# A change to a kernel

A Trainium2 kernel in raw Bass. Each change is traced through the code before it is run; then its result is given, and at the end why.

## The inputs

From the reference program:

~~~python
D_MODEL = 1024
BATCH = 1
SEQ = 256
DEPTH = 2
N_A_LAYERS = DEPTH // 2
N_B_LAYERS = DEPTH - N_A_LAYERS
PLE_DIM = 256
SSM_DIM = D_MODEL
SSM_GROUP_DIM = 16
SSM_GROUPS = SSM_DIM // SSM_GROUP_DIM
SSM_STATE = 64
SSM_CHUNK = 128
N_HEADS = 8
HEAD_DIM = 64
Q_BLOCK = 128
REL_BUCKETS = 32
REL_MAX_EXACT = REL_BUCKETS // 2
REL_MAX_DIST = 128
D_FF = 2816
CONV_WIDTH = 3
NEG_INF = -1e30
EPS = 1e-6
A_HEADS = 8
A_KV_HEADS = 2
A_WIDTH = A_HEADS * HEAD_DIM
A_KV_WIDTH = A_KV_HEADS * HEAD_DIM
IDX_HEADS = 4
IDX_DIM = 64
IDX_SCALE = (IDX_HEADS * IDX_DIM) ** -0.5
TOPK_MAX = 256
POOL_WINDOWS = (2, 4, 8, 16)
POOL_GROUP = 128
POOL_WIDTH = POOL_GROUP * len(POOL_WINDOWS)
EVEN_MIX_WIDTH = A_WIDTH + POOL_WIDTH
EVEN_IN_COLS = A_WIDTH + 2 * A_KV_WIDTH + IDX_HEADS * IDX_DIM + IDX_DIM + IDX_HEADS + POOL_WIDTH
C_HEADS = 16
C_WIDTH = C_HEADS * HEAD_DIM
D_FF_2 = -(-8 * D_MODEL // (3 * 256)) * 256
N_EVEN = (DEPTH + 1) // 2
N_ODD = DEPTH // 2
def setup_inputs(seed=0):
    out = dict(first_inputs(seed))
    for name, value in second_inputs(seed + 1).items():
        if name != "x":
            out[name + "_2"] = value
    return out
def setup_inputs(seed=0):
    import zlib
    import numpy as np
    out = dict(_drawn_inputs(seed))
    spreads = {}
    factors = {'ssm_norm': 3.835,
     'ssm_lambda_re': 8.0,
     'lambda_q1': 3.418,
     'lambda_k1': 4.62,
     'lambda_q2': 2.94,
     'lambda_k2': 4.326,
     'ple_norm': 3.691,
     'ev_q_norm_g_2': 8.0,
     'ev_k_norm_g_2': 8.0}
    for name, (base, spread) in spreads.items():
        noise = np.random.default_rng([zlib.crc32(name.encode()), seed]).standard_normal(out[name].shape)
        drawn = base * np.exp(spread * noise) if base else spread * noise
        out[name] = __import__('jax').numpy.asarray(drawn.astype(out[name].dtype))
    for name, factor in factors.items():
        out[name] = (out[name] * factor).astype(out[name].dtype)
    return out
~~~

## The kernel

This version passes the check below. Parts that the changes do not touch are left out, as marked.

~~~python
import math
from contextlib import ExitStack
import numpy as np
import concourse.bass as bass
from concourse import mybir
P = 128
D = 1024
T = 256
KT = D // P
TT = T // P
FF = 2816
STEPS = FF // (2 * P)
GROUPS, GDIM, STATE = 64, 16, 64
PAIRS = GROUPS // 2
HEADS, HD = 8, 64
SEL = 64
STICKS = 16
# ... lines 18 to 24 left out
SPLIT = 3
STAGES = [("w_in", 4), ("glu", 8), ("ffn0", 3 * STEPS), ("ple0", 5), ("kvq", 12), ("wo", 4),
          ("ffn1", 3 * STEPS), ("ple1", 5), ("evin", 7), ("evout", 4), ("ffn2", 3 * STEPS),
          ("qkv", 12), ("out", 4), ("ffn3", 3 * STEPS)]
START, BANK, N_SLOTS, _u = {}, {}, 0, 0
for _name, _n in STAGES:
    START[_name], BANK[_name] = N_SLOTS, _u
    N_SLOTS += _n
    _u += {"ffn": 2 * STEPS, "ple": 4}.get(_name[:3], _n)
UNITS = ["ssm", "s5", "ffn0", "ple0", "kv", "q", "diff", "ffn1", "ple1", "even", "mixed", "ffn2",
         "odd", "stick", "ffn3"]
UNIT = {n: i for i, n in enumerate(UNITS)}
SET = dict(ssm=2, s5=1, ffn0=0, ple0=0, kv=1, q=0, diff=1, ffn1=0, ple1=0, even=1, mixed=1,
# ... lines 38 to 50 left out
        self.sem, self.n, self.i, self.per = sem, 0, None, 0
# ... lines 52 to 58 left out
class Counts:
# ... lines 60 to 65 left out
    def up(self, ins, name):
        c = self.of(name)
        c.n += 1
        ins.then_inc(c.sem, 1)
    def up_and_wait(self, ins, name):
        self.up(ins, name)
        self.eng.wait_ge(self.of(name).sem, self.of(name).value())
    def tell(self, name):
        c = self.of(name)
        c.n += 1
        self.eng.sem_inc(c.sem, 1)
    def wait(self, name, k=1):
        c = self.of(name)
        c.n += k
        self.eng.wait_ge(c.sem, c.value())
# ... lines 81 to 87 left out
def program(nc, a, out):
# ... lines 89 to 91 left out
    with ctx:
        def sb(name, shape, dt=f32):
            return ctx.enter_context(nc.sbuf_tensor(name, shape, dt))
        ring = sb("ring", [P, RING, 2048])
        w_hi = sb("w_hi", [P, SPLIT, 2048], f32r)
        w_lo = sb("w_lo", [P, SPLIT, 2048], f32r)
        x = sb("x", [P, KT, T])
        sq = sb("sq", [P, KT, T])
# ... lines 100 to 103 left out
        with nc.sbuf_tensor("mix_r", [P, MIX], f32r) as mix_r:
# ... lines 105 to 111 left out
        acc = ctx.enter_context(nc.psum_tensor("acc", [P, 4, 512], f32))
        up = [ctx.enter_context(nc.psum_tensor(f"up{i}", [P, 2, T], f32)) for i in range(2)]
        aux = [ctx.enter_context(nc.psum_tensor(f"aux{i}", [P, 512], f32)) for i in range(2)]
        eps, neg_lam, sub_g, lam_e = little[:, 0:1], little[:, 1:2], little[:, 2:3], little[:, 3:5]
# ... lines 116 to 122 left out
        def sem(name):
            if name not in sems:
                sems[name] = ctx.enter_context(nc.semaphore(name))
            return sems[name]
# ... lines 127 to 154 left out
        (d_k, d_q, d_v, d_bias, d_tmp, d_sq, d_l, d_a, d_at, d_st, d_half) = carve(
            (KT, T), (KT, T), (TT, D), (HEADS, T), (3, 2 * T), (2, 2 * T), (2, 2 * T), (2, T),
            (2, 2 * T), (64,), (P,))
        at = KT * T * 2 + TT * D + HEADS * T + 5 * 2 * T
        d_sq_r = mix_r[:, at:at + 4 * T].rearrange("p (a b) -> p a b", a=2)
        at += 2 * 2 * T + 2 * T + 2 * 2 * T + 64 + P
        d_half_r = mix_r[:, at:at + P]
        d_row = d_a.rearrange("p a b -> p (a b)")[0:HEADS, 0:384]
        d_oh = mix[0:33, 0:384 + HEADS]
        (e_v, e_k, e_q, e_pl, e_tmp, e_sq, e_l, e_a, e_at, e_mask, e_causal, e_w, e_rel, e_st, e_m8,
# ... lines 165 to 169 left out
        e_sq_r = mix_r[:, at:at + 4 * T].rearrange("p (a b) -> p a b", a=2)
        at += 2 * 2 * T
        e_half_r = mix_r[:, at:at + P]
        e_pb = e_tmp.rearrange("p a b -> p (a b)")[:, 0:4 * (16 + T)].rearrange("p (a b) -> p a b", a=4)
        (k_k, k_q, k_v, k_mask, k_tri, k_z, k_t, k_b, k_a, k_out) = carve(
            (KT, T), (KT, T), (TT, D), (384,), (P,), (4, 384), (2, 384), (2, 384), (2, 384), (2, T))
        b_hi, b_lo = (v[:, START["w_in"] + 2].rearrange("p (r m c) -> p r m c", r=2, m=KT) for v in (w_hi, w_lo))
# ... lines 177 to 182 left out
        def hi(name):
            return opnd[SET[name]][:, 0]
# ... lines 185 to 188 left out
        def _(sp):
# ... lines 190 to 195 left out
            turns = N_SLOTS // RING - 1
# ... lines 197 to 200 left out
            for s in range(RING * (turns + 1), N_SLOTS):
# ... lines 202 to 209 left out
        def _(pool):
            c = Counts(pool, sem)
            def low_part(s, k=0):
                c.wait("w_hi_ready")
                r, b = (s + k) % RING, (s + k) % SPLIT
# ... lines 215 to 218 left out
            for s in range(1, START["glu"]):
# ... lines 220 to 226 left out
            for k, (f0, f1, op) in enumerate([(fr, fi, ALU.subtract), (fi, fr, ALU.add)]):
                c.up(nc.gpsimd.tensor_tensor(s_c[:, k], cr, f0, ALU.mult), "pool_step")
                c.up_and_wait(nc.gpsimd.tensor_tensor(s_cf, ci, f1, ALU.mult), "pool_step")
                c.up_and_wait(nc.gpsimd.tensor_tensor(s_c[:, k], s_c[:, k], s_cf, op), "s5_c_ready")
            def sums(n):
# ... lines 232 to 234 left out
                c.up(nc.gpsimd.tensor_tensor(m[:, :, 0], m[:, :, 0], r[:, :, 1], ALU.add), "s5_sum")
# ... lines 236 to 254 left out
            for s in range(START["glu"] + 1, START["glu"] + SPLIT):
                low_part(s)
            def low_parts(first, end):
                turns = (end - first) // RING
                with pool.Fori(0, turns) as i:
                    c.enter(i, w_hi_ready=RING, w_ready=RING)
                    for k in range(RING):
                        low_part(first, k)
                    c.leave(turns)
                for s in range(first + turns * RING, end):
                    low_part(s)
            low_parts(START["glu"] + SPLIT, START["evout"] + SPLIT)
            c.wait("pool_in", 2)
            src, dst = e_u, e_pb
            for g in range(4):
                wdt = 2 ** g
                c.up_and_wait(nc.gpsimd.tensor_tensor(dst[:, g:, 16:], src[:, g:, 16:], src[:, g:, 16 - wdt:16 + T - wdt],
                                                      ALU.add), "pool_step")
                src, dst = dst, e_pa if g % 2 == 0 else e_pb
            pool.wait_ge(dma["causal"], 48)
            for g in range(4):
                c.up(nc.gpsimd.tensor_tensor(e_cnt[:, g], e_cnt[:, g], (e_pa if g % 2 else e_pb)[:, g, 16:], ALU.mult),
# ... lines 277 to 283 stand in the diff
            A = nc.scalar.activation
            ahead = [0]
            def high_part(s, i=None):
                dyn = 0 if i is None else i
                act.wait_ge(ring_full[s % RING], dyn * 16 + 16 * (s // RING + 1))
                if s >= SPLIT:
                    act.wait_ge(sem("mm_done"), dyn * RING + (s - SPLIT + 1))
                c.up(A(w_hi[:, s % SPLIT], ring[:, s % RING], ACT.Copy), "w_hi_ready")
            def high_parts_to(s):
                while ahead[0] <= min(s, N_SLOTS - 1):
                    high_part(ahead[0])
                    ahead[0] += 1
            def new_operand(name, squares=True):
                for m in range(KT):
                    if squares:
                        c.up(A(sq[:, m], x[:, m], ACT.Square), "sq_ready")
                    c.up(A(hi(name)[:, m], x[:, m], ACT.Copy, scale=gain(name, m)), "hi_ready")
            def from_psum(name, m, src, buf, scale=1.0):
# ... lines 302 to 304 left out
                c.up_and_wait(A(b, src, ACT.Copy, scale=scale), "act_step")
                c.up(A(hi(name)[:, m], b, ACT.Copy), "hi_ready")
            def rms(tokens=False):
                nc.scalar.preload_act_table_set("natural_log_exp_and_others")
                c.wait("ssq")
                c.up_and_wait(A(rstd[:], aux[1][:, 0:T], ACT.Ln, scale=1.0 / D, bias=eps), "act_step")
                c.up(A(rstd[:], rstd[:], ACT.Exp, scale=-0.5), "rstd")
                if tokens:
                    c.up_and_wait(A(tok[:, 2:4], aux[0][:, 0:2], ACT.Ln, scale=1.0 / D, bias=eps), "act_step")
                    c.up(A(tok[:, 2:4], tok[:, 2:4], ACT.Exp, scale=-0.5), "rstd_tok")
# ... lines 315 to 323 left out
            for m in range(KT):
                c.up(A(hi("ssm")[:, m], x[:, m], ACT.Copy, scale=gain("ssm", m)), "hi_ready")
            high_parts_to(1)
            for m in range(KT):
                c.up(A(sq[:, m], x[:, m], ACT.Square), "sq_ready")
# ... lines 329 to 334 left out
            c.up(A(w[:, 4], s_phi, ACT.Sin, scale=TWO_PI), "s5_sc")
            c.up(A(w[:, 5], s_phi, ACT.Sin, scale=TWO_PI / 2), "s5_sc")
            c.up(A(s_e[:, 2], w[:, 12], ACT.Sin, scale=TWO_PI), "s5_sc")
            c.up(A(w[:, 13], w[:, 12], ACT.Sin, scale=TWO_PI / 2), "s5_sc")
            def s5_tables(g):
                q = slice(8 * g, 8 * g + 8)
                c.wait("s5_frac")
                c.up_and_wait(A(s_cs[:, q], s_sn[:, q], ACT.Sin, scale=TWO_PI / 2), "s5_sin")
                c.up(A(s_sn[:, q], s_sn[:, q], ACT.Sin, scale=TWO_PI), "s5_sin")
# ... lines 344 to 349 left out
            def u_high(m):
                act.wait_ge(sem("up_free"), m // 2 + 1)
                c.up(A(hi("s5")[:, m], sq[:, m], ACT.Copy), "u_hi")
# ... lines 353 to 358 left out
            c.up(A(b_hi, s_b, ACT.Copy), "b_hi")
            high_parts_to(START["glu"])
# ... lines 361 to 363 left out
            for m in range(KT):
                if m == KT - 2:
                    act.wait_ge(sem("s5_bu"), 2 * KT)
                    high_parts_to(START["glu"] + SPLIT - 1)
                c.wait("s5_ysum")
                c.up_and_wait(A(s_y[:, 1], s_y[:, 0], ACT.Gelu_apprx_tanh), "act_step")
                c.up(A(hi("s5")[:, m], s_y[:, 1], ACT.Copy), "hi_ready")
            def operand_tile(name, m):
                c.wait("x_ready")
                c.up(A(sq[:, m], x[:, m], ACT.Square), "sq_ready")
                c.up(A(hi(name)[:, m], x[:, m], ACT.Copy, scale=gain(name, m)), "hi_ready")
            for m in range(KT):
                s = START["glu"] + m
# ... lines 377 to 380 left out
            def ffn(l, end):
                S = START[f"ffn{l}"]
# ... lines 383 to 412 left out
            def pe_operand(l):
                act.wait_ge(dma[f"pe{l}"], 16)
                for k in range(2):
                    c.up(A(opnd[1][:, 0, 6 + k], f_pe[:, k], ACT.Copy), "pe_hi")
            def ple(l, ends):
                S = START[f"ple{l}"]
# ... lines 419 to 433 left out
            def head_norms(n, count, raw, sqb, sq_r, first, banks):
                if n < count:
                    if n >= 2:
                        act.wait_ge(sem("qk_ready"), first + n - 1)
                    c.wait("hn_raw")
                    c.up_and_wait(A(sqb[:, n % 2], raw[:, n % 3], ACT.Square), "act_step")
                    if n:
                        act.wait_ge(sem("hn_ssq"), first + n)
                    c.up(A(sq_r[:, 0], sqb[:, n % 2], ACT.Copy), "hn_sq")
                if 1 <= n <= count:
                    b = sqb[:, (n - 1) % 2]
# ... lines 445 to 447 left out
                    c.up_and_wait(A(b, banks[(n - 1) % 2], ACT.Ln, scale=1.0 / HD, bias=eps), "hn_ln")
                    c.up(A(b, b, ACT.Exp, scale=-0.5), "hn_rstd")
            def softmax_exp(n, lbuf, st):
                nk = P * (n % 2 + 1)
                c.wait("neg_max")
                b = n % 2
                for e in range(2):
                    L = lbuf[:, b].rearrange("p (c k) -> p c k", c=2)[:, e, 0:nk]
                    c.up(A(L, L, ACT.Exp, bias=st[:, 40 + 2 * b + e:41 + 2 * b + e],
                           accum_out=st[:, 44 + 2 * b + e:45 + 2 * b + e]), "exps")
            def attn_copy(n, at, per):
                nk = n % 2 + 1
                c.wait("at_ps")
                src = up[n % 2][:].rearrange("p a t -> p (a t)").rearrange("p (j k q) -> p j k q", j=per, k=4 // per)
                for j in range(per):
                    t = (n // 2) % 2
                    dst = at[:, per * t + j].rearrange("p (k q) -> p k q", k=2)[:, 0:nk, (n % 2) * P:(n % 2) * P + P]
                    c.up(A(dst, src[:, j, 0:nk], ACT.Copy), "at_sb")
# ... lines 466 to 469 left out
            S = START["kvq"]
# ... lines 471 to 477 left out
            act.dma_start(a["scratch"], d_row.unsqueeze(1).broadcast_to([HEADS, P, 384])).then_inc(dma["bias_w"], 16)
            act.wait_ge(dma["halves"], 16)
            c.up(A(d_half_r, d_half, ACT.Copy), "half_r")
            for n in range(8 + 1):
                high_parts_to(S + 4 + n + 2)
                if n == 4:
                    act.wait_ge(dma["bias_w"], 16)
# ... lines 485 to 508 stand in the diff
            ffn(1, "ple1")
            ple(1, ["even"])
            S = START["evin"]
            high_parts_to(S + 2)
            c.wait("mix_free")
            act.dma_start(e_half, a["halves"]).then_inc(dma["halves"], 16)
            act.dma_start(e_causal, a["causal"]).then_inc(dma["causal"], 16)
# ... lines 516 to 533 stand in the diff
                    from_psum("mixed", h, aux[h % 2][:, 0:T], e_out)
            for m in range(4):
                c.wait("pool_ps")
                from_psum("mixed", 4 + m, acc[:, m, 0:T], e_out, pcol("pscale", m, 1))
            residual("ffn2", START["evout"])
            ffn(2, "odd")
            S = START["qkv"]
            high_parts_to(S + 2)
            c.wait("mix_free")
            act.dma_start(k_mask, a["stickmask"]).then_inc(dma["stickmask"], 16)
            act.dma_start(k_tri, a["tri"]).then_inc(dma["stickmask"], 16)
            rms(True)
            for s in range(S, S + 12):
                high_parts_to(s + 2)
            high_parts_to(S + 14)
# ... lines 549 to 557 stand in the diff
                    h = n - 3
                    c.wait("log_a")
                    if h >= 2:
                        c.wait("stick_pv")
                    c.up(A(k_a[:, h % 2], k_z[:, h % 4], ACT.Exp), "a_sb")
                if n >= 6 and n % 2 == 0:
                    m = n // 2 - 3
                    act.wait_ge(sem("stick_pv"), 2 * m + 2)
                    from_psum("stick", m, aux[m % 2][:, 0:T], k_out)
            residual("ffn3", START["out"])
            ffn(3, None)
        @block.vector
        def _(dve):
            c = Counts(dve, sem)
            V = nc.vector
            def step(ins):
                c.up_and_wait(ins, "dve_step")
            def low_tile(name, m, squares=True):
                c.wait("hi_ready")
                c.up(V.scalar_tensor_tensor(lo(name)[:, m], x[:, m], gain(name, m), hi(name)[:, m].bitcast(f32),
# ... lines 578 to 580 left out
            def low_of(name, m, buf):
                c.wait("hi_ready")
                c.up(V.tensor_tensor(lo(name)[:, m], buf[:, m % 2], hi(name)[:, m].bitcast(f32), ALU.subtract),
                     "lo_ready")
            def add_square(m):
# ... lines 586 to 588 left out
                if m:
                    c.up(V.tensor_tensor(sq[:, 0], sq[:, 0], sq[:, m], ALU.add), "sq_sum")
            def over_rms(dst, u):
                c.up_and_wait(V.tensor_tensor(dst, up[u][:], rstd[:].unsqueeze(1).broadcast_to([P, 2, T]), ALU.mult),
# ... lines 593 to 596 left out
            def less_whole_turns(dst, src, tmp):
                step(V.tensor_scalar(tmp, src, ROUND, -ROUND, ALU.add, ALU.add))
                step(V.tensor_tensor(dst, src, tmp, ALU.subtract))
            dve.wait_ge(dma["s5_par"], 16)
            c.wait("dt")
            c.up_and_wait(V.tensor_tensor(w[:, 1], lr, w[:, 0], ALU.mult), "s5_mu")
# ... lines 603 to 607 left out
            c.tell("s5_turn")
            dve.wait_ge(dma["par"], 16)
            step(V.tensor_tensor(tok[:, 0:2], pcol("lam")[:, 0:2], pcol("lam")[:, 2:4], ALU.mult))
            c.up(V.tensor_scalar(sub_g, pcol("subln"), 1.0 - LAM_INIT, None, ALU.mult), "lam_prod")
            def s5_turns(g):
# ... lines 613 to 616 left out
                c.tell("s5_frac")
            def s5_cosines(g):
                q = slice(8 * g, 8 * g + 8)
                c.wait("s5_half")
                step(V.tensor_scalar(s_cs[:, q], s_cs[:, q], -2.0, 1.0, ALU.mult, ALU.add))
                c.tell("s5_tables")
            def s5_u_low(g):
                c.wait("u_hi", 2)
                q = slice(2 * g, 2 * g + 2)
                c.up(V.tensor_tensor(lo("s5")[:, q], sq[:, q], hi("s5")[:, q].bitcast(f32), ALU.subtract), "u_lo")
# ... lines 627 to 634 left out
            for h in (4, 2, 1):
                c.up_and_wait(V.tensor_tensor(sq[:, 0:h], sq[:, 0:h], sq[:, h:2 * h], ALU.add), "sq_sum")
# ... lines 637 to 639 left out
            step(V.tensor_scalar(neg_lam, neg_lam, -LAM_INIT, None, ALU.add))
            for s in range(4):
                if s == 0:
# ... lines 643 to 645 left out
                    step(V.tensor_scalar(w[:, 6], w[:, 6], -2.0, 1.0, ALU.mult, ALU.add))
                    step(V.tensor_tensor(w[:, 6], w[:, 6], s_mag, ALU.mult))
                    step(V.tensor_scalar(w[:, 6], w[:, 6], -1.0, None, ALU.add))
# ... lines 649 to 651 left out
                    step(V.tensor_tensor(w[:, 8], w[:, 8], w[:, 9], ALU.add))
# ... lines 653 to 655 left out
                    step(V.tensor_tensor(w[:, 9], w[:, 9], w[:, 10], ALU.add))
# ... lines 657 to 662 left out
                    step(V.tensor_scalar(s_e[:, 0], w[:, 13], -2.0, 1.0, ALU.mult, ALU.add))
                    step(V.tensor_scalar(s_e[:, 1], s_e[:, 2], -1.0, None, ALU.mult))
                    c.tell("s5_f")
# ... lines 666 to 669 left out
                dve.wait_ge(sem("mm_done"), START["w_in"] + s + 1)
                over_rms(sq[:, 2 * s:2 * s + 2], s % 2)
# ... lines 672 to 680 left out
            def s5_products(n):
# ... lines 682 to 686 left out
                bu = acc[:, 2 * (n % 2):2 * (n % 2) + 2].rearrange("p e (k t) -> p e k t", t=P)
                c.up(V.tensor_tensor(by_chunk(s_m[:, n % 3]), local(s_cs, n, 4), bu, ALU.mult), "s5_prod")
                c.up(V.tensor_tensor(by_chunk(s_m[:, 3]), local(s_sn, n, 4), bu, ALU.mult), "s5_prod")
            def s5_scans(n):
                z = s_m[:, n % 3]
                def scans(chunk):
                    q = slice(chunk * P, chunk * P + P)
                    for e in range(2):
                        r = s_mag[:, 2 * n + e:2 * n + e + 1].broadcast_to([P, P])
                        for k in range(2):
                            ins = V.tensor_tensor_scan(z[:, e, k, q], r, z[:, e, k, q],
                                                       s_init[:, e, k:k + 1] if chunk else 0.0, ALU.mult, ALU.add)
# ... lines 699 to 705 left out
                c.up(V.tensor_tensor(s_init[:, :, 0], s_t[:, 0, :, 0], s_t[:, 1, :, 1], ALU.add), "dve_step")
                step(V.tensor_tensor(s_init[:, :, 1], s_t[:, 0, :, 1], s_t[:, 1, :, 0], ALU.add))
                scans(1)
                c.tell("s5_scan")
# ... lines 710 to 716 left out
            def s5_output(m):
                dve.wait_ge(sem("s5_y"), 2 * m + 2)
                c.up_and_wait(V.scalar_tensor_tensor(s_y[:, 0], sq[:, m], pcol("dskip", m, 1), aux[m % 2][:, 0:T],
                                                     ALU.mult, ALU.add), "s5_ysum")
            def s5_low(m):
                c.wait("hi_ready")
                c.up(V.tensor_tensor(lo("s5")[:, m], s_y[:, 1], hi("s5")[:, m].bitcast(f32), ALU.subtract), "lo_ready")
# ... lines 724 to 739 left out
            s = START["glu"]
            c.wait("w_hi_ready", 4)
            c.up(V.tensor_tensor(w_lo[:, s % SPLIT], ring[:, s % RING], w_hi[:, s % SPLIT].bitcast(f32), ALU.subtract),
# ... lines 743 to 746 left out
            for m in range(KT):
                c.wait("gated")
                step(V.tensor_tensor(f_h[:, 0], up[m % 2][:, 0], f_gg[:, 0], ALU.mult))
                c.tell("up_free")
                c.up_and_wait(V.tensor_tensor(x[:, m], x[:, m], f_h[:, 0], ALU.add), "x_ready")
# ... lines 752 to 754 left out
            def ffn(l, end):
                S = START[f"ffn{l}"]
# ... lines 757 to 761 left out
                def tile(s, k, u, i, n, parity, part):
                    dve.wait_ge(sem("mm_done"), s + k + 1 if i is None else i * 6 + (s + k + 1))
                    us = f_u[:, 0:2, 2:258]
                    if conv:
                        over_rms(us, u)
                        for t in range(2):
# ... lines 768 to 774 left out
                            step(V.tensor_scalar(f_c[:, t], f_u[:, t, 2:258], w4[2], w4[3], ALU.mult, ALU.add))
                            step(V.scalar_tensor_tensor(f_c[:, t], f_u[:, t, 1:257], w4[1], f_c[:, t], ALU.mult, ALU.add))
                            ins = V.scalar_tensor_tensor(f_c[:, t], f_u[:, t, 0:256], w4[0], f_c[:, t], ALU.mult, ALU.add)
                            if t == 0:
                                c.up_and_wait(ins, "g_ready")
# ... lines 780 to 782 left out
                    else:
                        over_rms(us, u)
                        c.tell("g_ready")
# ... lines 786 to 790 left out
                    c.up_and_wait(V.tensor_tensor(hl, f_h[:, 0], hh.bitcast(f32), ALU.subtract), "h_ready")
# ... lines 792 to 803 left out
                for m in range(KT):
                    if m % 2 == 0:
                        c.wait("acc_bank") if m < KT - 2 else dve.wait_ge(sem("mm_done"), S + 33)
                    c.up_and_wait(V.tensor_tensor(x[:, m], x[:, m], acc[:, m // 2, (m % 2) * T:(m % 2) * T + T],
                                                  ALU.add), "x_ready")
# ... lines 809 to 817 left out
            def ple(l, ends):
                S = START[f"ple{l}"]
                u0 = BANK[f"ple{l}"]
                c.wait("rstd")
                for g in range(4):
                    b = 2 * (g % 2)
                    dve.wait_ge(sem("mm_done"), S + g + 2)
                    over_rms(f_u[:, b:b + 2, 2:258], (u0 + g) % 2)
                    c.tell("ple_u")
                    c.wait("gated")
                    step(V.tensor_tensor(f_c[:, b:b + 2], f_c[:, b:b + 2],
                                         acc[:, g].rearrange("p (a t) -> p a t", a=2), ALU.mult))
                    for e in range(2):
                        m = 2 * g + e
                        c.up_and_wait(V.tensor_tensor(x[:, m], x[:, m], f_c[:, b + e], ALU.add), "x_ready")
# ... lines 833 to 835 left out
                c.tell("mix_free")
# ... lines 837 to 839 left out
            def residual(name, S, u0):
                for g in range(4):
                    dve.wait_ge(sem("mm_done"), S + g + 1)
                    for e in range(2):
                        m = 2 * g + e
                        c.up_and_wait(V.tensor_tensor(x[:, m], x[:, m], up[(u0 + g) % 2][:, e], ALU.add), "x_ready")
                        if m:
                            low_tile(name, m - 1)
                    c.tell("up_free")
                low_tile(name, KT - 1)
            def values(s, u, dst, n):
# ... lines 851 to 862 stand in the diff
                nk = P * (n % 2 + 1)
                b = n % 2
                L = lbuf[:, b].rearrange("p (c k) -> p c k", c=2)[:, :, 0:nk]
                c.wait("scores")
                S2 = acc[:, 2 * b:2 * b + 2, 0:nk]
                c.up_and_wait(V.scalar_tensor_tensor(L, S2, HD ** -0.5, bias.unsqueeze(1).broadcast_to([P, 2, nk]),
                                                     ALU.mult, ALU.add), "scores_read")
                c.up(V.tensor_reduce(st[:, 40 + 2 * b:42 + 2 * b], L, AX.X, ALU.max, negate=True), "neg_max")
            def softmax_tail(n, lbuf, abuf, st, diff):
                nk = P * (n % 2 + 1)
                b = n % 2
                L = lbuf[:, b].rearrange("p (c k) -> p c k", c=2)[:, :, 0:nk]
# ... lines 875 to 879 left out
                if diff:
                    step(V.tensor_tensor(r[:, 1:2], r[:, 1:2], neg_lam, ALU.mult))
                    step(V.tensor_scalar(L[:, 1], L[:, 1], r[:, 1:2], None, ALU.mult))
                    c.up(V.scalar_tensor_tensor(abuf[:, b, 0:nk], L[:, 0], r[:, 0:1], L[:, 1], ALU.mult, ALU.add),
                         "probs")
                else:
                    ab = abuf[:, b].rearrange("p (c k) -> p c k", c=2)
                    step(V.tensor_scalar(ab[:, 0, 0:nk], L[:, 0], r[:, 0:1], None, ALU.mult))
                    c.up(V.tensor_scalar(ab[:, 1, 0:nk], L[:, 1], r[:, 1:2], None, ALU.mult), "probs")
# ... lines 889 to 892 left out
            S, u0 = START["kvq"], BANK["kvq"]
            c.wait("rstd_tok")
            for g in range(4):
                values(S + g, (u0 + g) % 2, d_v[:, :, g * 256:(g + 1) * 256], 256)
                c.tell("up_free")
                if g == 1:
                    c.wait("bias_ps")
                    c.up(V.tensor_copy(d_row, aux[0][0:HEADS, 0:384]), "bias_sb")
            c.wait("rstd")
            def diff_normed(n):
                c.wait("hn_rstd")
                dst = (d_k if n % 2 == 0 else d_q)[:, 2 * (n // 2):2 * (n // 2) + 2]
                c.up_and_wait(V.scalar_tensor_tensor(dst, d_tmp[:, n % 3].rearrange("p (a t) -> p a t", a=2),
                                                     pcol("qk", n % 2, 1),
                                                     d_sq[:, n % 2].rearrange("p (a t) -> p a t", a=2),
# ... lines 908 to 931 stand in the diff
                                                ALU.mult, ALU.subtract), "lo_ready")
            c.wait("at_ps", 2)
            residual("ffn1", START["wo"], BANK["wo"])
            pe_operand()
            ffn(1, "ple1")
            ple(1, ["even"])
            S, u0 = START["evin"], BANK["evin"]
            c.wait("rstd_tok")
            dve.wait_ge(sem("mm_done"), S + 1)
            for t in range(TT):
                step(V.tensor_scalar(e_v[:, t], up[u0 % 2][:, t, 0:P], tok[:, 2 + t:3 + t], None, ALU.mult))
                step(V.tensor_scalar(e_w[:, t], up[u0 % 2][:, t, P:P + 4], tok[:, 2 + t:3 + t], 1.0 / 16,
                                     ALU.mult, ALU.mult))
            c.tell("up_free")
            c.wait("rstd")
            def even_normed(n):
                c.wait("hn_rstd")
                src = e_tmp[:, n % 3].rearrange("p (a t) -> p a t", a=2)
                bc = e_sq[:, n % 2].rearrange("p (a t) -> p a t", a=2)
                if n == 0:
                    c.up_and_wait(V.scalar_tensor_tensor(e_k, src[:, 0], pcol("evqk", 0, 1), bc[:, 0],
                                                         ALU.mult, ALU.mult), "qk_ready")
                else:
                    c.up_and_wait(V.scalar_tensor_tensor(e_q[:, 2 * n - 2:2 * n], src, pcol("evqk", 1, 1), bc,
                                                         ALU.mult, ALU.mult), "qk_ready")
            def pooled_slot(g):
# ... lines 958 to 973 stand in the diff
                    step(V.max(e_m8, sc))
                    step(V.match_replace(sc, e_m8, sc, TAKEN))
                    if r in between:
                        between[r]()
# ... lines 978 to 994 stand in the diff
            for n in range(8 + 4):
                if n < 8:
                    softmax_head(n, e_l, e_st, e_mask[:, n % 2, 0:P * (n % 2 + 1)])
                if 1 <= n <= 8:
                    softmax_tail(n - 1, e_l, e_a, e_st, False)
                if n >= 7 and n % 2:
# ... lines 1001 to 1003 left out
            residual("ffn2", START["evout"], BANK["evout"])
            ffn(2, "odd")
            c.tell("mix_free")
            S, u0 = START["qkv"], BANK["qkv"]
            c.wait("rstd_tok")
            for g in range(4):
                values(S + g, (u0 + g) % 2, k_v[:, :, g * 256:(g + 1) * 256], 256)
                c.tell("up_free")
            c.wait("rstd")
            for n in range(8):
                dve.wait_ge(sem("mm_done"), S + 5 + n)
                dst = (k_k if n % 2 == 0 else k_q)[:, 2 * (n // 2):2 * (n // 2) + 2]
                over_rms(dst, (u0 + 4 + n) % 2)
                c.tell("stick_qk")
            dve.wait_ge(dma["stickmask"], 32)
            for n in range(STICKS + 3):
                if n < STICKS:
                    c.wait("z_ps")
                    if n >= 4:
                        c.wait("a_sb")
                    c.up(V.scalar_tensor_tensor(k_z[:, n % 4], acc[:, n % 2, 0:384], HD ** -0.5, k_mask,
                                                ALU.mult, ALU.add), "z_sb")
                if n >= 3:
                    h = n - 3
                    c.wait("remain")
                    c.up(V.tensor_tensor(k_z[:, h % 4], k_z[:, h % 4], acc[:, 2 + h % 2, 0:384], ALU.subtract),
                         "log_a")
# ... lines 1031 to 1037 stand in the diff
                    low_of("stick", (n - 7) // 2, k_out)
            low_of("stick", 6, k_out)
            low_of("stick", 7, k_out)
            residual("ffn3", START["out"], BANK["out"])
            ffn(3, None)
        @block.tensor
        def _(pe):
# ... lines 1045 to 1059 left out
            def up_slot(name, s, i=None, fresh=False, tiles=2):
                slot_ready(s, i)
                o = bank(i)
                b = s % SPLIT
                for k in range(KT):
                    if fresh:
                        c.wait("hi_ready")
                        c.wait("lo_ready")
                    for m in range(tiles):
                        w = slice((2 * k + m) * P, (2 * k + m + 1) * P)
                        ins = three(o[:, m], w_hi[:, b, w], w_lo[:, b, w], hi(name)[:, k], lo(name)[:, k],
                                    k == 0 and m == 0, k == KT - 1)
                c.up(ins, "mm_done")
            def token_slot(name, s, fresh=False):
                slot_ready(s)
                o = bank()
                b = s % SPLIT
                for k in range(KT):
                    if fresh:
                        c.wait("hi_ready")
                        c.wait("lo_ready")
                    for t in range(TT):
                        w = slice(2 * k * P, (2 * k + 2) * P)
                        q = slice(t * P, (t + 1) * P)
                        ins = three(o[:, t], hi(name)[:, k, q], lo(name)[:, k, q], w_hi[:, b, w], w_lo[:, b, w],
                                    k == 0 and t == 0, k == KT - 1)
                c.up(ins, "mm_done")
            def down_slot(s, ops, first, last, i=None, each=False, added=None):
                slot_ready(s, i)
                b = s % SPLIT
                for m in range(KT):
                    if added is not None and m % 2 == 0:
                        pe.wait_ge(sem("x_ready"), added + m + 2)
                    for k in range(2):
                        w = slice((8 * k + m) * P, (8 * k + m + 1) * P)
                        ins = three(acc[:, m // 2, (m % 2) * T:(m % 2) * T + T], w_hi[:, b, w], w_lo[:, b, w],
# ... lines 1096 to 1100 left out
            def rms(tokens=False, adds=KT - 1):
                c.wait("sq_sum", adds)
                ins = MM(aux[1][:, 0:T], ones, sq[:, 0], start=True, stop=True)
                if tokens:
                    for t in range(TT):
                        ins = MM(aux[0][:, t:t + 1], sq[:, 0, t * P:(t + 1) * P], ones[:, 0:1], start=True, stop=True)
# ... lines 1107 to 1110 left out
            S = START["w_in"]
# ... lines 1112 to 1118 left out
            def s5_in(n):
# ... lines 1120 to 1124 left out
                for e in range(2):
                    r = slice(32 * (2 * b + e), 32 * (2 * b + e) + 32)
                    for k in range(2):
                        ins = three(acc[:, 2 * b + e, k * T:(k + 1) * T], b_hi[r, k, m], b_lo[r, k, m],
                                    hi("s5")[r, m], lo("s5")[r, m], True, True)
# ... lines 1130 to 1156 left out
            S = START["glu"]
            for m in range(KT):
                up_slot("s5", S + m, fresh=(m == 0))
            def ffn(l, name):
                S = START[f"ffn{l}"]
# ... lines 1162 to 1184 left out
            def ple(l):
                S = START[f"ple{l}"]
# ... lines 1187 to 1194 left out
            def head_stats(n, sq_r, half_r, banks):
# ... lines 1196 to 1199 left out
                MM(banks[n % 2], half_r, sq_r[:, 0], start=True, stop=False, skip_group_check=True)
                c.up(MM(banks[n % 2], half_r, sq_r[:, 1], start=False, stop=True, skip_group_check=True), "hn_ssq")
            def transposes(n, abuf, per):
                nk = n % 2 + 1
# ... lines 1204 to 1206 left out
                for j in range(per):
                    for k in range(nk):
# ... lines 1209 to 1217 left out
            S = START["kvq"]
# ... lines 1219 to 1224 left out
            c.up(MM(aux[0][0:HEADS, 0:384], d_oh[:, 384:384 + HEADS], d_oh[:, 0:384], start=True, stop=True), "bias_ps")
            token_slot("kv", S + 2)
            token_slot("kv", S + 3)
            c.wait("hi_ready", 8)
            c.wait("lo_ready", 8)
            c.wait("half_r")
            for n in range(8 + 1):
                if n < 8:
                    up_slot("kv" if n % 2 == 0 else "q", S + 4 + n)
                if n >= 1:
                    head_stats(n - 1, d_sq_r, d_half_r, [acc[:, 0], acc[:, 1]])
            c.wait("hn_ln", 2)
            c.wait("qk_ready", 8)
            def diff_scores(n):
                h, qb = n // 2, n % 2
                if n >= 2:
                    c.wait("scores_read")
                for e in range(2):
                    r = slice(HD * e, HD * e + HD)
                    ins = MM(acc[:, 2 * (n % 2) + e, 0:P * (qb + 1)], d_q[r, h, qb * P:(qb + 1) * P],
                             d_k[r, h, 0:P * (qb + 1)], start=True, stop=True)
                c.up(ins, "scores")
            def diff_values(h):
                pe.wait_ge(sem("at_sb"), 2 * h + 2)
                if h >= 2:
# ... lines 1250 to 1266 stand in the diff
            assert used[0] == BANK["wo"]
            for g in range(4):
                up_slot("diff", S + g, fresh=(g == 0))
            ffn(1, "ffn1")
            ple(1)
            S = START["evin"]
            assert used[0] == BANK["evin"]
            token_slot("even", S, fresh=True)
            rms(True)
            banks = [aux[0][:], aux[1][:]]
            up_slot("even", S + 1)
            up_slot("even", S + 2)
# ... lines 1279 to 1285 stand in the diff
                             e_pl[r, 1 + h // 2, qb * P:(qb + 1) * P], e_pl[r, 0, 0:P * (qb + 1)],
                             start=True, stop=True)
                c.up(ins, "idx_ps")
            index_scores(0)
            up_slot("even", S + 3)
            index_scores(1)
            up_slot("even", S + 4)
            head_stats(1, e_sq_r, e_half_r, banks)
            up_slot("even", S + 5)
# ... lines 1295 to 1303 stand in the diff
                if n >= 2:
                    c.wait("scores_read")
                for e in range(2):
                    r = slice(HD * e, HD * e + HD)
                    ins = MM(acc[:, 2 * (n % 2) + e, 0:P * (qb + 1)], e_q[r, h, qb * P:(qb + 1) * P],
                             e_k[r, 0:P * (qb + 1)], start=True, stop=True)
                c.up(ins, "scores")
            at0 = 2 * HEADS
            for n in range(8 + 4):
# ... lines 1313 to 1316 left out
                if n >= 5 and n % 2:
                    h = (n - 5) // 2
                    pe.wait_ge(sem("at_sb"), at0 + 4 * (h + 1))
                    if h >= 2:
                        pe.wait_ge(sem("hi_ready"), KT * UNIT["mixed"] + h - 1)
                    for e in range(2):
                        o = aux[h % 2][HD * e:HD * e + HD]
                        at = e_at[:, 2 * (h % 2) + e]
# ... lines 1325 to 1329 left out
                if n == 9:
                    c.wait("scores_read", 2)
                    c.wait("pooled")
                    for m in range(4):
                        c.up(MM(acc[:, m, 0:T], e_pw[:, m], e_cnt[:, m], start=True, stop=True), "pool_ps")
            S = START["evout"]
            assert used[0] == BANK["evout"]
# ... lines 1337 to 1340 left out
            S = START["qkv"]
# ... lines 1342 to 1351 left out
            for n in range(STICKS + 4):
                if n < STICKS:
                    m, r = n // 2, slice(HD * (n % 2), HD * (n % 2) + HD)
                    if n >= 2:
                        c.wait("z_sb")
                    MM(acc[:, n % 2, 0:T], k_k[r, m, 0:P], k_q[r, m, 0:T], start=True, stop=True)
                    c.up(MM(acc[:, n % 2, T:T + P], k_k[r, m, P:T], k_q[r, m, P:T], start=True, stop=True), "z_ps")
                if 2 <= n < STICKS + 2:
                    h = n - 2
                    c.wait("brk")
                    if h >= 2:
                        c.wait("log_a")
                    o, b = acc[:, 2 + h % 2], k_b[:, h % 2]
# ... lines 1365 to 1368 left out
                if n >= 4:
# ... lines 1370 to 1372 left out
                    if h % 2 == 0 and m >= 2:
                        pe.wait_ge(sem("hi_ready"), KT * UNIT["stick"] + m - 1)
# ... lines 1375 to 1380 left out
            S = START["out"]
# ... lines 1382 to 1401 left out
def _stream(i):
# ... lines 1403 to 1430 left out
    assert len(s) == N_SLOTS
# ... lines 1432 to 1443 left out
def _layout(i):
# ... lines 1445 to 1476 left out
    wb = np.concatenate([i["rel_bias"], np.full((1, HEADS), NEG, f)])
# ... lines 1478 to 1488 left out
def kernel(**inputs):
# ... lines 1490 to 1495 left out
    scratch = nc.dram_tensor("bias_rows", (HEADS * P * 384,), f32, kind="Internal").ap()
    a["scratch"] = scratch.rearrange("(h p m) -> h p m", h=HEADS, p=P)
    a["scratch_toeplitz"] = bass.AP(tensor=scratch.tensor, offset=P - 1, ap=[[383, P], [P * 384, HEADS], [1, T]])
# ... lines 1499 to 1502 left out
~~~

## The check

Each version is built for the chip and then run in the instruction-level simulator with its race detector on. The run must end, and the outputs must be finite and agree with the reference within bounds. A version can fail by a data race, a semaphore race, a deadlock, NaN or inf, wrong values, a read of memory that it has not written, or a refusal by the build. The simulator fills memory that was never written with NaN and refuses most reads of bytes that still belong to an earlier tile. The race detector takes semaphore waits and drains, with what follows from them, as order. Queue order serves between TensorE's matmuls and transposes, except in the row-tile case below; on another engine it does not order a compute instruction's write after an earlier compute instruction's read, whatever the distance. It also counts as data races, when nothing orders them, two engines on one PSUM bank and 32-partition quadrant, reads included; two matmuls from different row tiles of one tiling mode into one bank and quadrant; and two Pool instructions in which different Q7 cores both read or both write the same 16 partitions, the cores being counted from each operand's start partition. A wait on an engine's compute instruction covers its earlier compute instructions. Most reads of SBUF or PSUM bytes last written under another tensor's name are refused, padding included.

## Change 1, to the kernel above

~~~diff
--- before.py
+++ after.py
@@ -277,7 +277,14 @@
                      "pool_step")
             pool.wait_ge(sem("pool_step"), c.of("pool_step").value())
             c.up(nc.gpsimd.tensor_tensor(e_cnt, e_cnt, e_u[:, :, 16:], ALU.subtract), "pooled")
-            low_parts(START["evout"] + SPLIT, N_SLOTS)
+            low_parts(START["evout"] + SPLIT, START["out"] + SPLIT)
+            for h in range(STICKS):
+                c.wait("z_sb")
+                if h >= 2:
+                    c.wait("brk")
+                c.up(nc.gpsimd.scalar_tensor_tensor(k_t[:, h % 2], k_z[:, h % 4], -1.0, k_z[:, h % 4], ALU.mult, ALU.max),
+                     "z_abs")
+            low_parts(START["out"] + SPLIT, N_SLOTS)
         @block.scalar
         def _(act):
             c = Counts(act, sem)
@@ -485,24 +492,26 @@
                     act.dma_start(d_bias, a["scratch_toeplitz"]).then_inc(dma["bias_r"], 16)
                 head_norms(n, 8, d_tmp, d_sq, d_sq_r, 0, [acc[:, 0], acc[:, 1]])
             high_parts_to(S + 14)
-            for n in range(2 * HEADS + 9):
-                if n < 2 * HEADS:
-                    softmax_exp(n, d_l, d_st)
-                if 3 <= n < 2 * HEADS + 3:
-                    attn_copy(n - 3, d_at, 1)
-                if n % 2 and 5 <= n < 2 * HEADS + 5:
-                    h = (n - 5) // 2
+            for n in range(2 * HEADS + 10):
+                if n % 2 and 7 <= n < 2 * HEADS + 7:
+                    h = (n - 7) // 2
                     c.wait("pv")
                     c.up(A(sq[:, h], aux[h % 2][:, 0:T], ACT.Copy), "o_raw")
                     c.up(A(d_q[:, h], aux[h % 2][:, 0:T], ACT.Square), "o_sq")
-                if n % 2 == 0 and 8 <= n < 2 * HEADS + 8:
-                    h = n // 2 - 4
+                if n % 2 and 9 <= n < 2 * HEADS + 9:
+                    h = (n - 9) // 2
                     c.wait("o_ssq")
                     c.up_and_wait(A(d_q[:, h], aux[h % 2][:, T:2 * T], ACT.Ln, scale=1.0 / P, bias=eps), "o_ln")
                     c.up(A(d_q[:, h], d_q[:, h], ACT.Exp, scale=-0.5), "o_rstd")
-                if n % 2 == 0 and n >= 10:
+                if n % 2 and n >= 11:
                     c.wait("o_norm")
-                    c.up(A(hi("diff")[:, n // 2 - 5], sq[:, n // 2 - 5], ACT.Copy, scale=sub_g), "hi_ready")
+                    c.up(A(hi("diff")[:, (n - 11) // 2], sq[:, (n - 11) // 2], ACT.Copy, scale=sub_g), "hi_ready")
+                if 3 <= n < 2 * HEADS + 3:
+                    attn_copy(n - 3, d_at, 1)
+                if n < 2 * HEADS:
+                    softmax_exp(n, d_l, d_st)
+            c.wait("o_norm")
+            c.up(A(hi("diff")[:, HEADS - 1], sq[:, HEADS - 1], ACT.Copy, scale=sub_g), "hi_ready")
             residual("ffn1", START["wo"])
             act.dma_start(f_pe[:, 0:2], a["p1"]).then_inc(dma["pe1"], 16)
             pe_operand(1)
@@ -516,18 +525,23 @@
             act.dma_start(e_cnt, a["count"]).then_inc(dma["causal"], 16)
             act.dma_start(e_pw, a["pool_w"]).then_inc(dma["causal"], 16)
             rms(True)
+            e_relu = e_at.rearrange("p a b -> p (a b)").rearrange("p (q h k) -> p q h k", q=2, h=4)
             for n in range(3 + 1):
                 high_parts_to(S + (3, 5, 6, 8)[n])
+                if n in (1, 2):
+                    nk = P * n
+                    c.wait("idx_ps")
+                    c.up(A(e_relu[:, n - 1, :, 0:nk], acc[:, 0:4, 0:nk], ACT.Relu), "idx_relu")
                 if n == 0:
                     act.wait_ge(dma["halves"], 32)
                     c.up(A(e_half_r, e_half, ACT.Copy), "half_r")
                 head_norms(n, 3, e_tmp, e_sq, e_sq_r, 8, [aux[0][:], aux[1][:]])
             high_parts_to(S + 9)
             for n in range(8 + 5):
+                if 3 <= n < 11:
+                    attn_copy(n - 3, e_at, 2)
                 if n < 8:
                     softmax_exp(n, e_l, e_st)
-                if 3 <= n < 11:
-                    attn_copy(n - 3, e_at, 2)
                 if n >= 6 and n % 2 == 0:
                     c.wait("pv")
                     h = n // 2 - 3
@@ -549,9 +563,8 @@
             nc.scalar.preload_act_table_set("natural_log_exp_and_others")
             for n in range(STICKS + 5):
                 if n < STICKS:
-                    c.wait("z_sb")
+                    c.wait("z_abs")
                     t = k_t[:, n % 2]
-                    c.up_and_wait(A(t, k_z[:, n % 4], ACT.Abs), "act_step")
                     c.up_and_wait(A(t, t, ACT.Exp, scale=-1.0), "act_step")
                     c.up(A(t, t, ACT.Ln, bias=1.0), "log1p")
                 if 3 <= n < STICKS + 3:
@@ -851,12 +864,11 @@
                 dve.wait_ge(sem("mm_done"), s + 1)
                 for t in range(TT):
                     step(V.tensor_scalar(dst[:, t], up[u][:, t, 0:n], tok[:, 2 + t:3 + t], None, ALU.mult))
-            def head_raw(n, s, u, tmp, sqb, sq_r, normed=None):
+            def head_raw(n, s, u, tmp):
                 dve.wait_ge(sem("mm_done"), s + 1)
                 over_rms(tmp[:, n % 3].rearrange("p (a t) -> p a t", a=2), u)
                 c.tell("hn_raw")
-                if normed and n >= 2:
-                    normed(n - 2)
+            def head_low(n, sqb, sq_r):
                 c.wait("hn_sq")
                 c.up(V.tensor_tensor(sq_r[:, 1], sqb[:, n % 2], sq_r[:, 0].bitcast(f32), ALU.subtract), "hn_lo")
             def softmax_head(n, lbuf, st, bias):
@@ -908,24 +920,26 @@
                                                      ALU.mult, ALU.mult), "qk_ready")
             for n in range(8 + 2):
                 if n < 8:
-                    head_raw(n, S + 4 + n, (u0 + 4 + n) % 2, d_tmp, d_sq, d_sq_r, diff_normed)
-                else:
+                    head_raw(n, S + 4 + n, (u0 + 4 + n) % 2, d_tmp)
+                if n >= 2:
                     diff_normed(n - 2)
+                if n < 8:
+                    head_low(n, d_sq, d_sq_r)
             dve.wait_ge(dma["bias_r"], 16)
-            for n in range(2 * HEADS + 9):
+            for n in range(2 * HEADS + 10):
                 if n < 2 * HEADS:
                     h = n // 2
                     bias = d_bias[:, h, 0:T] if n % 2 else d_bias[:, h, P:T]
                     softmax_head(n, d_l, d_st, bias)
                 if 1 <= n <= 2 * HEADS:
                     softmax_tail(n - 1, d_l, d_a, d_st, True)
-                if n % 2 and n >= 9:
-                    h = (n - 9) // 2
+                if n % 2 == 0 and 10 <= n < 2 * HEADS + 10:
+                    h = (n - 10) // 2
                     c.wait("o_raw")
                     c.wait("o_rstd")
                     c.up(V.tensor_tensor(sq[:, h], sq[:, h], d_q[:, h], ALU.mult), "o_norm")
-                if n % 2 == 0 and n >= 10:
-                    h = n // 2 - 5
+                if n % 2 and n >= 11:
+                    h = (n - 11) // 2
                     dve.wait_ge(sem("o_norm"), h + 1)
                     c.wait("hi_ready")
                     c.up(V.scalar_tensor_tensor(lo("diff")[:, h], sq[:, h], sub_g, hi("diff")[:, h].bitcast(f32),
@@ -958,16 +972,14 @@
                 dve.wait_ge(sem("mm_done"), S + 6 + g)
                 over_rms(e_u[:, 2 * g:2 * g + 2, 16:], (u0 + 5 + g) % 2)
                 c.tell("pool_in")
+            e_relu = e_at.rearrange("p a b -> p (a b)").rearrange("p (q h k) -> p q h k", q=2, h=4)
             def index(qb, between):
                 nk = P * (qb + 1)
                 sc = e_mask[:, qb, 0:nk]
-                c.wait("idx_ps")
-                step(V.tensor_copy(sc, e_causal[:, qb, 0:nk]))
+                c.wait("idx_relu")
                 for h in range(4):
-                    rel = acc[:, h, 0:nk]
-                    step(V.tensor_scalar(e_rel[:, 0:nk], rel, 0.0, e_w[:, qb, h:h + 1], ALU.max, ALU.mult))
-                    step(V.tensor_tensor(sc, sc, e_rel[:, 0:nk], ALU.add))
-                c.tell("idx_read")
+                    step(V.scalar_tensor_tensor(sc, e_relu[:, qb, h, 0:nk], e_w[:, qb, h:h + 1],
+                                                sc if h else e_causal[:, qb, 0:nk], ALU.mult, ALU.add))
                 if -1 in between:
                     between[-1]()
                 for r in range(SEL // 8):
@@ -978,17 +990,21 @@
                 step(V.tensor_scalar(sc, sc, TAKEN / 2, NEG, ALU.is_gt, ALU.mult))
                 step(V.tensor_tensor(sc, sc, e_causal[:, qb, 0:nk], ALU.add))
             def raw(n, s):
-                head_raw(n, S + s, (u0 + s) % 2, e_tmp, e_sq, e_sq_r)
+                head_raw(n, S + s, (u0 + s) % 2, e_tmp)
+            def low(n):
+                head_low(n, e_sq, e_sq_r)
             raw(0, 1)
             step(V.tensor_copy(e_pl[:, 0], e_tmp[:, 0, T:2 * T]))
+            low(0)
             for b in (e_u, e_pa):
                 step(V.memset(b[:, :, 0:16], 0.0))
             dve.wait_ge(sem("mm_done"), S + 3)
             over_rms(e_pl[:, 1:3], (u0 + 2) % 2)
             c.tell("idx_ready")
             dve.wait_ge(dma["causal"], 48)
-            index(0, {3: lambda: raw(1, 3), 6: lambda: even_normed(0)})
-            index(1, {-1: lambda: raw(2, 4), 2: lambda: even_normed(1), 5: lambda: pooled_slot(0)})
+            index(0, {4: lambda: raw(1, 3), 7: lambda: low(1)})
+            even_normed(0)
+            index(1, {-1: lambda: raw(2, 4), 1: lambda: low(2), 3: lambda: even_normed(1), 5: lambda: pooled_slot(0)})
             even_normed(2)
             step(V.memset(e_pb[:, :, 0:16], 0.0))
             pooled_slot(1)
@@ -1031,7 +1047,6 @@
                 if 1 <= n <= STICKS:
                     c.wait("log1p")
                     h = n - 1
-                    dve.wait_ge(sem("z_sb"), n)
                     c.up(V.scalar_tensor_tensor(k_b[:, h % 2], k_z[:, h % 4], 0.0, k_t[:, h % 2], ALU.max, ALU.add),
                          "brk")
                 if n >= 7 and n % 2:
@@ -1250,17 +1265,17 @@
                     pe.wait_ge(sem("o_ln"), h - 1)
                 ins = head_values(h, aux[h % 2], d_v[:, :, h * P:(h + 1) * P], d_at[:, h % 2], P)
                 c.up(ins, "pv")
-            for n in range(2 * HEADS + 6):
+            for n in range(2 * HEADS + 7):
                 if n < 2 * HEADS:
                     diff_scores(n)
                 if 3 <= n < 2 * HEADS + 3:
                     transposes(n - 3, d_a, 1)
-                if n % 2 and n >= 7:
-                    h = (n - 7) // 2
+                if n % 2 == 0 and n >= 8:
+                    h = n // 2 - 4
                     c.wait("o_sq")
                     c.up(MM(aux[h % 2][:, T:2 * T], ones, d_q[:, h], start=True, stop=True), "o_ssq")
-                if n % 2 and 5 <= n < 2 * HEADS + 5:
-                    diff_values((n - 5) // 2)
+                if n % 2 == 0 and 6 <= n < 2 * HEADS + 6:
+                    diff_values(n // 2 - 3)
             c.wait("scores_read", 2)
             c.wait("at_sb", 2)
             S = START["wo"]
@@ -1279,7 +1294,7 @@
             c.wait("half_r")
             head_stats(0, e_sq_r, e_half_r, banks)
             def index_scores(qb):
-                c.wait("idx_read" if qb else "idx_ready")
+                c.wait("idx_relu" if qb else "idx_ready")
                 for h in range(4):
                     r = slice(HD * (h % 2), HD * (h % 2) + HD)
                     ins = MM(acc[:, h, 0:P * (qb + 1)],
@@ -1295,9 +1310,8 @@
             up_slot("even", S + 6)
             head_stats(2, e_sq_r, e_half_r, banks)
             c.wait("hn_ln", 2)
-            c.wait("qk_ready")
-            c.wait("qk_ready", 2)
-            c.wait("idx_read")
+            c.wait("idx_relu")
+            c.wait("qk_ready", 3)
             pe.wait_ge(sem("up_free"), BANK["evout"])
             def even_scores(n):
                 h, qb = n // 2, n % 2
~~~

### Trace

1. The diff hunk by hunk, in order.
 - Pool: `low_parts` is split at `START["out"] + SPLIT`. Between the parts, 16 trips write `k_t[:, h % 2]` from `k_z[:, h % 4]`, wait on `z_sb` and `brk`, and raise the new `z_abs`.
 - ACT diff loop: range 25 becomes 26. The o_raw/o_sq, o_ln/o_rstd and hi steps now stand on odd n, ahead of `attn_copy` and `softmax_exp`. One more `o_norm` wait and `hi_ready` copy follow the loop.
 - ACT even stage: Relu of `acc[:, 0:4]` into `e_relu`, a view of `e_at`, raising `idx_relu`. `attn_copy` moves before `softmax_exp`.
 - ACT stick: the `z_sb` wait and the Abs go, and a `z_abs` wait comes.
 - DVE: `head_raw` is split into `head_raw` and `head_low`. Diff range 25 becomes 26, with o_norm on even n from 10 and lo on odd n from 11.
 - DVE index: reads `e_relu`, no longer `acc`, and callbacks move.
 - DVE stick: `wait_ge(sem("z_sb"), n)` goes.
 - PE: diff range 22 becomes 23, values and ssq move to even n. `idx_read` waits become `idx_relu`, and the qk_ready waits merge into 3.

2. Pool split. Slots from evout+3 up to out+2 need ACT's high parts. `high_parts_to(S + 14)` with S = qkv reaches qkv+14 = out+2, because "qkv" has 12 slots. That call stands before the stick loop, so Pool can reach its 16 trips without the later ACT work.

3. Stick buffers. Does Pool's write of `k_t[h % 2]` come after the last read? At h=2, `c.wait("brk")` asks for 1, which is DVE's read of h=0; that in turn waited for `log1p`, ACT's last write. At h=15 it asks for 14, which is h=13. `k_z[h % 4]` is overwritten by z_sb(h+4) only after `a_sb`, which follows log_a, brk, log1p and z_abs of h. The removed DVE `z_sb` wait is covered by log1p(h) ← z_abs(h) ← Pool's `c.wait("z_sb")`. Value: max(-z, z) = |z|, as Abs gave. All operands are SBUF and start at partition 0, so no PSUM operand reaches Pool. This closes.

4. kvq `head_raw`/`head_low`. For n = 0..7 the sequence is raw(n), diff_normed(n-2) from n=2, then the hn_sq wait; n = 8 and 9 do diff_normed(6) and (7). The old callback was at the same place, so the order is identical.

5. Diff loop, first trips. PE n=6: `diff_values(0)` waits for at_sb 2, whose units 0 and 1 ACT copies at n=3 and 4. ACT n=7: pv(0), o_raw(0), o_sq(0). PE n=8: o_ssq(0) after o_sq, then values(1) with at_sb 4 (ACT n=6). ACT n=9: pv(1), o_ssq(0), o_ln, o_rstd. DVE n=10: o_norm(0). ACT n=11: `c.wait("o_norm")` asks for 1 and hi(0) is written. DVE n=11: lo(0). Each wait is met by an earlier or same trip.

6. Is a bank shared in the middle of this? `aux[h % 2]` holds pv in 0:T and ssq in T:2T. PE's o_ssq(h) comes after `c.wait("o_sq")`, so ACT's two reads are over. ACT's Ln is over before values(h+2), through `pe.wait_ge(sem("o_ln"), h - 1)`. For `d_at`, unit 4 is copied after at_ps(4), issued at PE n=7 behind values(0) at n=6; a wait on that PE instruction covers the earlier values. This closes.

7. Last trips. HEADS = 8.
 - PE: range(23), n = 0..22. Values at even 6..20 give h = 0..7; o_ssq at even 8..22 gives h = 0..7.
 - ACT: range(26), n = 0..25. pv at odd 7..21 is 8 times (n < 23). o_ssq at odd 9..23 is 8 times (n < 25).
 - ACT `if n % 2 and n >= 11:` has no upper bound: n = 11, 13, 15, 17, 19, 21, 23, 25 is 8 trips, h = (n-11)//2 = 0..7.
 - DVE: range(26). `n % 2 == 0 and 10 <= n < 26` gives 10..24, which is 8 `c.up(..., "o_norm")`. lo at odd 11..25 is 8.

8. What remains after the loop on ACT? `c.wait("o_norm")` followed by a copy into `hi("diff")[:, HEADS - 1]`. The trip n=25 has already written h=7, so this is a ninth wait. `Counts.wait` does `c.n += k` and then `wait_ge(c.sem, c.value())`, so ACT asks for 9. DVE raises o_norm 8 times, and no other printed line raises it. The old loop was range(25) with the bound n >= 10 on even n, which gave exactly 8 and no tail. The tail would suit a loop ending at n=24, where n=23 is h=6; with 26 trips it is a duplicate.

9. Can anything later raise o_norm? DVE goes on to `c.wait("at_ps", 2)` and `residual("ffn1", ...)`, which raises x_ready, lo_ready and up_free, not o_norm, and needs ACT's high parts for the `wo` slots to go on. ACT is in-order behind the wait, so `residual("ffn1", START["wo"])` on ACT is never issued. High parts stop at kvq+14 = wo+2; PE can run three of the four wo slots, then `slot_ready` for wo+3 and DVE's `mm_done` wait for it stay open. All engines stop.

10. Even stage, briefly. ACT n=1 meets idx_ps 1 after `index_scores(0)`; PE's `index_scores(1)` waits for idx_relu 1, and the later wait is 2. ACT n=2 needs qk_ready 9, given by even_normed(0) after index(0), before raw(2). These counts close: diff gave 8 qk_ready, and 3 follow. The stage is not reached anyway.

11. Weighing. No unordered access was found before the diff tail, and the Pool write of `k_t` is closed by its brk wait. The ninth o_norm wait is certain on every schedule: 9 asked, 8 given. The forecast is a hang at the end of the diff attention loop on ACT.

Verdict before the run: it deadlocks (chance of passing: 3 in 100).

### Result

The version was refused by the build.

~~~text
ValueError: I-404: Engine Pool is invalid for TensorScalarPtr instruction. Must be DVE. A scalar_tensor_tensor runs only on the Vector engine (DVE), and the compiler refuses the program. Use nc.vector.scalar_tensor_tensor
  line 1514, in kernel: program(nc, a, out)
  line 209, in program: @block.gpsimd
  line 285, in _: c.up(nc.gpsimd.scalar_tensor_tensor(k_t[:, h % 2], k_z[:, h % 4], -1.0, k_z[:, h % 4], ALU.mult, ALU.max),
~~~

## Trying a fix

The message refuses `nc.gpsimd.scalar_tensor_tensor`, the line that change 1 adds in Pool's 16-trip loop; this form runs only on the Vector engine. No printed Pool line but this one uses it. The repair must give |z| in `k_t` and raise `z_abs` once per trip, after the last write. Pool already runs `tensor_tensor`, so z - z, then 0 - z, then the maximum with z supply it, with `pool_step` waits between dependent instructions. Moving the work to DVE or restoring ACT's Abs would undo the aim. The build stopped before the fault of trace steps 7 and 8 could show: ACT's loop asks for `o_norm` eight times, at odd n 11 to 25, the tail asks a ninth time, and DVE raises eight. The duplicated tail goes too.

~~~diff
--- before.py
+++ after.py
@@ -283,6 +283,8 @@
                 if h >= 2:
                     c.wait("brk")
-                c.up(nc.gpsimd.scalar_tensor_tensor(k_t[:, h % 2], k_z[:, h % 4], -1.0, k_z[:, h % 4], ALU.mult, ALU.max),
-                     "z_abs")
+                t, z = k_t[:, h % 2], k_z[:, h % 4]
+                c.up_and_wait(nc.gpsimd.tensor_tensor(t, z, z, ALU.subtract), "pool_step")
+                c.up_and_wait(nc.gpsimd.tensor_tensor(t, t, z, ALU.subtract), "pool_step")
+                c.up(nc.gpsimd.tensor_tensor(t, t, z, ALU.max), "z_abs")
             low_parts(START["out"] + SPLIT, N_SLOTS)
         @block.scalar
@@ -511,6 +513,4 @@
                 if n < 2 * HEADS:
                     softmax_exp(n, d_l, d_st)
-            c.wait("o_norm")
-            c.up(A(hi("diff")[:, HEADS - 1], sq[:, HEADS - 1], ACT.Copy, scale=sub_g), "hi_ready")
             residual("ffn1", START["wo"])
             act.dma_start(f_pe[:, 0:2], a["p1"]).then_inc(dma["pe1"], 16)
~~~

Pool keeps only two-tensor instructions, each dependent pair has a completion wait, and `z_abs` is still raised 16 times. The `brk` wait guards the first of the three writes. Finite z gives exactly |z|, also for masked scores. Without the tail, `o_norm` is asked for 8 times and raised 8 times, and `hi_ready` rises 8 times for "diff". Left are the build's view of a maximum on Pool and the regrouped index stage, whose printed counts close. Chance of passing: 80 in 100.

The patched version was refused by the build.

~~~text
AssertionError: tensor_tensor on nc.gpsimd: max with in0 dt.float32, in1 dt.float32 and out dt.float32 has no Pool-engine datapath: with a floating-point out the Pool engine runs only pow, or add, subtract and mult on floating-point inputs (neuron-cc: NCC_IBIR766 "the Pool engine only supports pow/add/subtract/mult for float TensorTensor", or NCC_IXCG966 / NCC_IXCG083 when in0 is a 32- or 64-bit integer); use nc.vector.tensor_tensor
  line 1514, in kernel: program(nc, a, out)
  line 209, in program: @block.gpsimd
  line 288, in _: c.up(nc.gpsimd.tensor_tensor(t, t, z, ALU.max), "z_abs")
~~~

### A second try, on top of the first

The run shows that the first try fell short: the refused form was rightly found, but its replacement on Pool was refused as well. The new message names the last of the three inserted instructions, `ALU.max` on fp32; for a float output Pool's `tensor_tensor` has only pow, add, subtract and mult. A square and a root would overflow on masked scores near -1e30. The message points to the Vector engine, where `scalar_tensor_tensor` with mult and max gives |z| in one instruction. The Abs still leaves ACT, and `z_abs` keeps its 16 raises. DVE needs two waits: its own `z_sb` before it reads `k_z`, and, from n = 2, `brk` at n - 1 before it overwrites `k_t[:, n % 2]`. Pool's loop and the split around it then have no use and go.

~~~diff
--- before.py
+++ after.py
@@ -278,14 +278,5 @@
             pool.wait_ge(sem("pool_step"), c.of("pool_step").value())
             c.up(nc.gpsimd.tensor_tensor(e_cnt, e_cnt, e_u[:, :, 16:], ALU.subtract), "pooled")
-            low_parts(START["evout"] + SPLIT, START["out"] + SPLIT)
-            for h in range(STICKS):
-                c.wait("z_sb")
-                if h >= 2:
-                    c.wait("brk")
-                t, z = k_t[:, h % 2], k_z[:, h % 4]
-                c.up_and_wait(nc.gpsimd.tensor_tensor(t, z, z, ALU.subtract), "pool_step")
-                c.up_and_wait(nc.gpsimd.tensor_tensor(t, t, z, ALU.subtract), "pool_step")
-                c.up(nc.gpsimd.tensor_tensor(t, t, z, ALU.max), "z_abs")
-            low_parts(START["out"] + SPLIT, N_SLOTS)
+            low_parts(START["evout"] + SPLIT, N_SLOTS)
         @block.scalar
         def _(act):
@@ -1038,6 +1029,10 @@
                     if n >= 4:
                         c.wait("a_sb")
-                    c.up(V.scalar_tensor_tensor(k_z[:, n % 4], acc[:, n % 2, 0:384], HD ** -0.5, k_mask,
-                                                ALU.mult, ALU.add), "z_sb")
+                    c.up_and_wait(V.scalar_tensor_tensor(k_z[:, n % 4], acc[:, n % 2, 0:384], HD ** -0.5, k_mask,
+                                                         ALU.mult, ALU.add), "z_sb")
+                    if n >= 2:
+                        dve.wait_ge(sem("brk"), n - 1)
+                    c.up(V.scalar_tensor_tensor(k_t[:, n % 2], k_z[:, n % 4], -1.0, k_z[:, n % 4], ALU.mult, ALU.max),
+                         "z_abs")
                 if n >= 3:
                     h = n - 3
~~~

The instruction form is one that DVE already runs with SBUF operands. At trip n DVE has issued n - 1 `brk` raises, so the new wait can end; ACT's Exp and Ln of the same `k_t` half precede that `brk` through `log1p`. ACT asks for 16 `z_abs` and gets 16. PE takes `z_sb` as before. What remains is a fault in the reordered diff or index stages, never run so far, where the printed counts close. Chance of passing: 83 in 100.

The patched version passed the check.

The pass confirms that the build accepts the patched version and that its order holds in the check; it was not run on a chip. The patch cures the fault, but gives up Pool's share of the work, though not ACT's relief. Try 1's "would undo the aim" is thus too strong. "DVE needs two waits" is false: the `z_sb` wait also covers the earlier `brk`. "Near -1e30" guesses at left-out mask values.

## Why change 1 failed

An operation has to exist on the engine that is to issue it, and the build tests this before any buffer, count or wait matters. Both refusals state their rule in the message. Before the change ACT took the magnitude itself, with `A(t, k_z[:, n % 4], ACT.Abs)`, so these operands put no such demand on Pool.

The tail's rule is separate: a wait may ask for no more increments than are ever raised. The build stopped before that hang could run.

On a chip. The build refuses this version, so no program exists and nothing reaches a chip.

The trace in hindsight. Step 3 went wrong. It judged the new Pool instruction by "All operands are SBUF and start at partition 0, so no PSUM operand reaches Pool", and took for granted that Pool executes `scalar_tensor_tensor`. Memory, waits and value were tested, not the operation on that engine. The printed code gave a warning: every other Pool compute call shown is `nc.gpsimd.tensor_tensor`, and every other `scalar_tensor_tensor` is on `V`. That pattern does not prove the rule, but it made the call the first thing to question. Try 1 repeated the slip one level down: the other printed Pool calls use mult, add and subtract, none of them `ALU.max`.

Steps 7 and 8 recount correctly, and step 9 rightly finds no later raise of `o_norm`. The patched version lacks the tail, but no version with the tail reached a run, so its hang rests on the count. Step 9 misplaces where DVE would stop. In the first `wo` group DVE's `residual` calls `low_tile(name, m - 1)` at m = 1, and its `c.wait("hi_ready")` needs a copy that the blocked ACT never issues. DVE stops there, before that group's `c.tell("up_free")` and before any `mm_done` wait for `wo`+3. How many `wo` slots PE could run rests on its `bank` function, whose lines are left out, so the three of step 9 are not shown. Step 11's ranking was wrong, since a build refusal precedes any hang.

To carry over. When a change adds an instruction or moves one to another engine, check that the engine accepts both the instruction and its ALU operation before tracing waits. On Pool the build refuses `scalar_tensor_tensor`, and a float `tensor_tensor` with max, however well the semaphores close.
